# A change to a kernel

A Trainium2 kernel in raw Bass. Each change is traced through the code before it is run; then its result is given, and at the end why.

## The inputs

From the reference program:

~~~python
D_MODEL = 1024
BATCH = 1
SEQ = 256
DEPTH = 1
MLA_HEADS = 8
MLA_Q_RANK = 384
MLA_KV_RANK = 256
MLA_NOPE = 64
MLA_ROPE = 32
MLA_V = 64
MLA_SCALE = 1.0 / math.sqrt(MLA_NOPE + MLA_ROPE)
ROPE_THETA = 10000.0
FOX_HEADS = 8
FOX_DIM = 64
FOX_SCALE = 1.0 / math.sqrt(FOX_DIM)
D_FF = 2816
CONV_WIDTH = 3
BLOCK_Q = 128
EPS = 1e-6
N_ADA = 6
IN_SPLITS = (
    MLA_Q_RANK,
    MLA_KV_RANK,
    MLA_ROPE,
    FOX_HEADS * FOX_DIM,
    FOX_HEADS * FOX_DIM,
    FOX_HEADS * FOX_DIM,
    FOX_HEADS,
    D_MODEL,
    D_MODEL,
)
D_IN = sum(IN_SPLITS)
IN_OFFSETS = tuple(int(v) for v in np.cumsum(IN_SPLITS)[:-1])
D_MIX = D_MODEL
D_CONV = D_MIX // 2
D_ATTN = D_MIX - D_CONV
CONV_GROUPS = 8
HEAD_DIM = 64
V_DIM = 2 * HEAD_DIM
N_HEADS = D_ATTN // V_DIM
Q_WIDTH = N_HEADS * 2 * HEAD_DIM
D_IN_2 = 3 * D_CONV + 2 * Q_WIDTH + N_HEADS * V_DIM
Q_BLOCK = 128
N_EXPERT_GROUPS = 4
EXPERTS_PER_GROUP = 8
TOP_K = 2
D_EXPERT = D_MODEL // 2
_drawn_inputs = setup_inputs
def setup_inputs(seed=0):
    out = dict(first_inputs(seed))
    for name, value in second_inputs(seed + 1).items():
        if name != "x":
            out[name + "_2"] = value
    return out
def setup_inputs(seed=0):
    import zlib
    import numpy as np
    out = dict(_drawn_inputs(seed))
    spreads = {}
    factors = {'q_norm_g': 3.365,
     'kv_norm_g': 2.671,
     'conv_b': 3.641,
     'q_norm_g_2': 2.728,
     'k_norm_g_2': 3.502,
     'lambda_k2_2': 3.998,
     'conv_out_g_2': 11.115,
     'attn_subln_g_2': 12.358,
     'ffn_norm_g_2': 5.17}
    for name, (base, spread) in spreads.items():
        noise = np.random.default_rng([zlib.crc32(name.encode()), seed]).standard_normal(out[name].shape)
        drawn = base * np.exp(spread * noise) if base else spread * noise
        out[name] = __import__('jax').numpy.asarray(drawn.astype(out[name].dtype))
    for name, factor in factors.items():
        out[name] = (out[name] * factor).astype(out[name].dtype)
    return out
~~~

## The kernel

This version passes the check below. Parts that the changes do not touch are left out, as marked.

~~~python
import math
from contextlib import ExitStack
import numpy as np
import concourse.bass as bass
from concourse import mybir
F32 = mybir.dt.float32
F32R = mybir.dt.float32r
I32 = mybir.dt.int32
ALU = mybir.AluOpType
ACT = mybir.ActivationFunctionType
AX_X = mybir.AxisListType.X
P = 128
SEQ = 256
TT = SEQ // P
D = 1024
KD = D // P
EPS = 1e-6
# ... lines 18 to 29 left out
D_CONV = 512
# ... lines 31 to 40 left out
CHUNK = 2 * 520
CHUNKS = 4
ROW = {}
# ... lines 44 to 52 left out
XT_BASE = {0: 0, 1: 4, 2: 4 + KD, 4: 4 + 3 * KD}
SQ_BASE = {0: 0, 1: KD, 2: 2 * KD}
IN_BASE = {0: 0, 1: KD, 3: 2 * KD}
# ... lines 56 to 64 left out
def build(nc, t, out):
    ctx = ExitStack()
    sems = {}
    def S(name):
        if name not in sems:
            sems[name] = ctx.enter_context(nc.semaphore(name))
        return sems[name]
    def sb(name, shape, dt=F32):
        return ctx.enter_context(nc.sbuf_tensor(name, shape, dt))
    with ctx:
        ps = ctx.enter_context(nc.psum_tensor("ps", [P, 8, 512], F32))
        ring = sb("ring", [P, RING1, SLOT])
        work = sb("work", [P, 2 * SLOT])
        with nc.sbuf_tensor("wl", [P, CHUNKS, CHUNK], F32R) as wl:
            pass
        slot6 = sb("slot6", [P, SLOT])
        with nc.sbuf_tensor("wh", [P, CHUNKS, CHUNK], F32R) as wh:
            pass
        slot3 = sb("slot3", [P, SLOT])
        with nc.sbuf_tensor("hL", [P, KD, SEQ], F32R) as hL:
            pass
        slot7a = sb("slot7a", [P, KD * SEQ])
        hH = sb("hH", [P, KD, SEQ], F32R)
        aH = sb("aH", [P, 12, SEQ], F32R)
        aL = sb("aL", [P, 12, SEQ], F32R)
        xT = sb("xT", [P, KD, SEQ])
        wa = sb("wa", [P, 3072])
        wb = sb("wb", [P, 4096])
        wc = sb("wc", [P, 1920])
        colT = sb("colT", [P, 3 * P])
        adaT = sb("adaT", [P, 6 * KD])
        cact = sb("cact", [P, KD])
        c_rows = sb("c_rows", [KD, P])
        scale_m = sb("scale_m", [P, KD])
        scale_f = sb("scale_f", [P, KD])
# ... lines 100 to 105 stand in the diff
        tri, ones = tri_ones[:, 0:P], tri_ones[:, P:2 * P]
        mask = sb("mask", [P, 3 * P])
        minus_half = sb("minus_half", [P, 16])
        invf = sb("invf", [P, HALF])
# ... lines 110 to 114 left out
        ms = sb("ms", [P, 16])
        rstd = sb("rstd", [P, 16])
# ... lines 117 to 122 left out
        nFT = sb("nFT", [HEADS, SEQ])
# ... lines 124 to 132 left out
        rows = wc[:, 0:3 * P].rearrange("p (i n) -> p i n", i=3)
        ada_rows = (wc[:, 3 * P:3 * P + 512], flatE[:, 0:512], wc[:, 3 * P:3 * P + 512])
        x_tok = wa[:, 0:TT * D].rearrange("p (t d) -> p t d", t=TT)
        n_sq = wb[:, 0:KD * SEQ].rearrange("p (k n) -> p k n", k=KD)
        n_t = wb[:, KD * SEQ:2 * KD * SEQ].rearrange("p (k n) -> p k n", k=KD)
        n_row = wc[:, 1152:1152 + SEQ]
        CKQ = Q_RANK + KV_RANK + ROPE
        cqkv = wc[:, 0:TT * CKQ].rearrange("p (t n) -> p t n", t=TT)
# ... lines 141 to 145 left out
        v_tok = wb[:, 3072:4096].rearrange("p (t n) -> p t n", t=TT)
        rope_tmp = wc[:, 1408:1920].rearrange("p (i n) -> p i n", i=2)
        sig = flatE[:, 0:4096].rearrange("p (m n) -> p m n", m=16)
        qT = flatE[:, 4096:6144].rearrange("p (h n) -> p h n", h=HEADS)
# ... lines 150 to 155 stand in the diff
            i = (a - 2 * HEADS) % 4
            return prob[:, i, :] if i < 3 else wa[:, 1024:1024 + 3 * P]
        yF = wb[:, 0:2048].rearrange("p (m n) -> p m n", m=KD)
        conv = flatE[:, 0:2048].rearrange("p (b m n) -> p b m n", b=2, m=4)
        actF = flatE[:, 2048:3072].rearrange("p (b m n) -> p b m n", b=2, m=2)
        q2 = wa[:, 0:1024].rearrange("p (t n) -> p t n", t=TT)
        k2 = wa[:, 1024:2048].rearrange("p (t n) -> p t n", t=TT)
        v2 = wa[:, 2048:3072].rearrange("p (t n) -> p t n", t=TT)
# ... lines 164 to 166 left out
        cz = wb[:, 2048:3072].rearrange("p (m n) -> p m n", m=4)
# ... lines 168 to 172 left out
        squares_junk = wa[:, 1408:1408 + SEQ].rearrange("p (t n) -> p t n", t=TT)
# ... lines 174 to 209 left out
        def rows_of(w, c0, n, k0=0, kn=None):
# ... lines 211 to 213 left out
        def item(name, kn, n, srcs, per_chunk, acc=None):
# ... lines 215 to 242 left out
        for i, acc in enumerate((2, 0, 0, 0)):
# ... lines 244 to 264 left out
        for nm, c, acc in (("q2", 3, 0), ("k2", 4, 2), ("v2", 5, 0), ("xc", 0, 2), ("cg", 2, 0), ("bg", 1, 0)):
# ... lines 266 to 268 left out
        IT = {}
        n_chunk = n_ada = 0
        loaded = [0] * 8
        for i, it in enumerate(items):
# ... lines 273 to 297 left out
        def _(sp):
            def load_rows():
                n_rows = 0
                sp.wait_ge(S("row_steps"), 1)
                def row_dma(r, src, c0=0, n=P):
                    i, p0 = divmod(r, P)
                    k = src.shape[0]
                    sp.dma_start(rows[p0:p0 + k, i, c0:c0 + n], src).then_inc(S("rows_loaded"), 16)
# ... lines 306 to 321 left out
            for i, it in enumerate(items):
                if i == RING1:
                    load_rows()
                if i >= RING1:
                    before = items[i - RING1]
                    if before["chunks"]:
                        sp.wait_ge(S("chunk_low"), before["c1"])
                    else:
                        sp.wait_ge(S("ada_used"), before["ada"])
                for c0, n, src in it["srcs"]:
                    sp.dma_start(slot_view(it)[:, :, c0:c0 + n], src).then_inc(S(f"slot{it['slot']}_loaded"), 16)
            def expert(w, e, c0, n):
                return w[e][:, c0:c0 + n] if isinstance(e, int) else w[bass.ds(e, 1)].rearrange("e p n -> (e p) n")[:, c0:c0 + n]
            def load(i, w, e, k0, kn, width, name):
                sp.dma_start(slot(i)[:, k0 * width:(k0 + kn) * width], expert(w, e, k0 * width, kn * width)).then_inc(S(name), 16)
            def load_half7(dst, e, k0):
                sp.dma_start(dst, expert(w_gate, e, D_EXP * k0, D_EXP * 4)).then_inc(S("slot7_loaded"), 16)
# ... lines 339 to 364 left out
            for i in sorted(last, key=lambda i: last[i]["c1"]):
                sp.wait_ge(S("chunk_low"), last[i]["c1"])
# ... lines 367 to 373 left out
            sp.wait_ge(S("chunk_used"), n_chunk)
# ... lines 375 to 420 left out
        def _(pool):
            chain = [0]
            def link(ins):
                chain[0] += 1
                ins.then_inc(S("pool_chain"), 1)
                pool.wait_ge(S("pool_chain"), chain[0])
# ... lines 427 to 445 left out
            def power(name, n, count=1):
                pool.wait_ge(S(f"{name}_ms"), count)
                nc.gpsimd.tensor_tensor(rstd[:, 0:n], ms[:, 0:n], minus_half[:, 0:n], ALU.pow)\
# ... lines 449 to 452 left out
            power("norm", TT, 3)
            pool.wait_ge(S("norm_ms"), 4)
            nc.gpsimd.tensor_tensor(rstd[:, TT:2 * TT], ms[:, TT:2 * TT], minus_half[:, 0:TT], ALU.pow)\
# ... lines 456 to 461 stand in the diff
                    .then_inc(S("sub_rstd"), 1)
            power("cv", 16)
            power("norm", TT, 5)
        @block.scalar
        def _(act):
            chain = [0]
            def link(ins):
                chain[0] += 1
                ins.then_inc(S("act_chain"), 1)
                act.wait_ge(S("act_chain"), chain[0])
            def split(name, a=0, b=None):
                it = IT[name]
                for ci in range(a, len(it["chunks"]) if b is None else b):
                    c = it["c0"] + ci
                    if ci == 0:
                        act.wait_ge(S(f"slot{it['slot']}_loaded"), it["loaded"])
                    if c >= CHUNKS:
                        act.wait_ge(S("chunk_used"), c - CHUNKS + 1)
                    src, n = raw_chunk(it, ci)
                    nc.scalar.activation(wh[:, c % CHUNKS, 0:n], src, ACT.Copy).then_inc(S("chunk_high"), 1)
            def done(name):
                act.wait_ge(S("chunk_used"), IT[name]["c1"])
# ... lines 484 to 493 left out
            def norm_square(n, k, ready):
                act.wait_ge(S("xT_ready"), ready)
                nc.scalar.activation(n_sq[:, k, :], xT[:, k, :], ACT.Square).then_inc(S("norm_sq"), 1)
# ... lines 497 to 499 left out
            def norm_high(n, shift, k0=0, k1=KD):
                for k in range(k0, k1):
                    act.wait_ge(S("norm_t"), IN_BASE[n] + k + 1)
                    if shift is None:
                        ins = nc.scalar.activation(hH[:, k, :], n_t[:, k, :], ACT.Copy)
                    else:
                        ins = nc.scalar.activation(hH[:, k, :], n_t[:, k, :], ACT.Identity, bias=shift[:, k:k + 1])
                    ins.then_inc(S("norm_high"), 1)
# ... lines 508 to 511 left out
            nc.scalar.activation(trig[:, 4], trig[:, 2], ACT.Sin, scale=0.5).then_inc(S("rope_steps"), 1)
# ... lines 513 to 526 left out
            for i in range(2):
                nc.scalar.activation(fqT[:, 2 * i:2 * i + 2, :].rearrange("p a b -> p (a b)"), ps[:, IT["fq"]["acc"] + i, :],
                                     ACT.Copy, scale=FOX_SCALE).then_inc(S("fq_out"), 1)
# ... lines 530 to 532 left out
            for i in range(2):
                nc.scalar.activation(fkT[:, 2 * i:2 * i + 2, :].rearrange("p a b -> p (a b)"), ps[:, IT["fk"]["acc"] + i, :],
                                     ACT.Copy).then_inc(S("fk_out"), 1)
# ... lines 536 to 549 left out
            def uq_out(i):
                for tt in range(TT):
                    nc.scalar.activation(q_tok[:, tt, 4 * i:4 * i + 4, :].rearrange("p h n -> p (h n)"),
                                         ps[:, IT[f"uq{i}"]["acc"] + tt, 0:384], ACT.Copy).then_inc(S("uq_out"), 1)
            def ukv_out(i):
                for tt in range(TT):
# ... lines 556 to 558 left out
                    nc.scalar.activation(v_tok[:, tt, 256 * i:256 * i + 256].rearrange("p (h n) -> p h n", h=4),
                                         kv[:, :, NOPE:NOPE + VDIM], ACT.Copy).then_inc(S("ukv_out"), 1)
# ... lines 561 to 570 left out
            def gate_out(j):
# ... lines 572 to 574 left out
                for i in range(2):
                    nc.scalar.activation(sig[:, 4 * j + 2 * i:4 * j + 2 * i + 2, :].rearrange("p a b -> p (a b)"),
                                         ps[:, IT[f"g{j}"]["acc"] + i, :], ACT.Copy).then_inc(S("gate_out"), 1)
            split("g1", 0, 2)
            gate_out(0)
            for i in range(4):
                act.wait_ge(S("k_turned"), i + 1)
                nc.scalar.activation(kT[0:QK, 2 * i:2 * i + 2, :].rearrange("p a b -> p (a b)"), ps[0:QK, 6 + i % 2, :],
                                     ACT.Copy).then_inc(S("kT_out"), 1)
# ... lines 584 to 589 left out
            def turn_out(a):
# ... lines 591 to 593 left out
                nc.scalar.activation(pT[:, a % 2, :], ps[:, 4, 0:3 * P], ACT.Copy).then_inc(S("att_pT"), 1)
            def o_high(j):
                act.wait_ge(S("att_pv"), 2 * j + 2)
                nc.scalar.activation(aH[:, (j + 4) % 8, :], ps[:, 5 + j % 2, 0:SEQ], ACT.Copy).then_inc(S("o_high"), 1)
# ... lines 598 to 620 left out
            for m in range(KD):
# ... lines 622 to 624 left out
                nc.scalar.activation(hH[:, m, :], yF[:, m, :], ACT.Copy).then_inc(S("y_high"), 1)
# ... lines 626 to 630 left out
            def conv_first(j):
                done(f"up{j}")
                if j >= 2:
                    act.wait_ge(S("act_f"), j - 1)
# ... lines 635 to 643 left out
            def ff_high(j):
                act.wait_ge(S("act_f"), j + 1)
                if j >= UP_A:
                    act.wait_ge(S("chunk_used"), IT["dn2"]["c1"])
                k = 2 * j if j < UP_A else 2 * (j - UP_A)
                nc.scalar.activation(aH[:, k:k + 2, :], actF[:, j % 2], ACT.Copy).then_inc(S("ff_high"), 1)
# ... lines 650 to 664 left out
            for j in range(UP_A + 2, 11):
                after_up(j - 2, f"up{j}")
            after_up(9, "dn3")
            after_up(10, "dn4")
# ... lines 669 to 679 stand in the diff
            split("xc", 0, 2)
            act.wait_ge(S("k2_out"), 2)
            act.wait_ge(S("q2_ms"), 1)
            nc.scalar.activation(sq2, k2, ACT.Square).then_inc(S("k2_sq"), 1)
# ... lines 684 to 691 stand in the diff
            done("xc")
            for i in range(2):
                nc.scalar.activation(cz[:, 2 * i:2 * i + 2, :].rearrange("p a b -> p (a b)"), ps[:, IT["xc"]["acc"] + i, :],
                                     ACT.Copy).then_inc(S("xc_out"), 1)
            for i in range(2):
                act.wait_ge(S("k2_turned"), i + 1)
                nc.scalar.activation(kT2[:, 2 * i:2 * i + 2, :].rearrange("p a b -> p (a b)"), ps[:, 6 + i, :], ACT.Copy,
                                     scale=colT[:, ROW["kg2"]:ROW["kg2"] + 1]).then_inc(S("kT2_out"), 1)
# ... lines 700 to 705 stand in the diff
            w2c = ROW["conv_w2"]
            def squares_o2(h):
                act.wait_ge(S("o2_out"), h + 1)
                if h:
# ... lines 710 to 713 left out
            def high_o2(h):
                act.wait_ge(S("o2_turned"), h + 1)
                nc.scalar.activation(aH[:, 4 + h, :], ps[:, 5, 256 * (h % 2):256 * (h % 2) + 256], ACT.Copy,
                                     scale=sub8[:, 0:1]).then_inc(S("mix_high"), 1)
            exps(N1)
            exps(N1 + 1)
            for st in range(N2):
# ... lines 721 to 723 left out
                elif 5 <= st < 7:
# ... lines 725 to 746 left out
            for m in range(4):
                act.wait_ge(S("mixF"), m + 1)
                nc.scalar.activation(aH[:, m, :], cy[:, m, :], ACT.Copy).then_inc(S("mix_high"), 1)
# ... lines 750 to 757 left out
            act.wait_ge(S("norm_rstd"), 5)
            for i in range(4):
                hf, tt = divmod(i, 2)
                nc.scalar.activation(hnH[:, tt, 512 * hf:512 * hf + 512], ps[:, 2 * tt + hf, :], ACT.Copy,
                                     scale=rstd[:, tt:tt + 1]).then_inc(S("hn_high"), 1)
# ... lines 763 to 766 left out
            def gather_out(count):
                for i in range(4):
                    act.wait_ge(S("gathered"), count + (i + 1))
                    for kk in range(2):
                        g2 = ROW["ffn_g2"] + 2 * i + kk
                        ins = nc.scalar.activation(xg[:, 2 * i + kk, :], ps[:, 6 + i % 2, SEQ * kk:SEQ * kk + SEQ], ACT.Copy,
                                                   scale=colT[:, g2:g2 + 1])
# ... lines 774 to 777 left out
            with act.Fori(0, n) as p:
                with act.Fori(0, TURNS) as g:
                    turn = p * TURNS + g
                    act.wait_ge(S("put_turned"), turn + 1)
                    nc.scalar.activation(putT.rearrange("p a b -> p (a b)"), ps[:, 5, :], ACT.Copy).then_inc(S("putT_out"), 1)
                    for r in range(2):
# ... lines 784 to 786 left out
                        nc.scalar.activation(eactT.rearrange("p a b -> p (a b)"), ps[:, 2, :], ACT.Copy).then_inc(S("e_actT"), 1)
# ... lines 788 to 793 left out
        def _(pe):
            def mm(o_, l, r, start, stop):
                return nc.tensor.matmul(o_, l, r, start=start, stop=stop, skip_group_check=True)
            def chunk(name, ci, xh, xl, by_token, banks=None, first=True, last=True, ready=None):
                it = IT[name]
                n = it["n"]
                b0 = it["acc"] if banks is None else banks
                main = n if n > 520 else min(n, 512)
                k0, kn = it["chunks"][ci]
                c = it["c0"] + ci
                pe.wait_ge(S("chunk_low"), c + 1)
                for kk in range(kn):
                    k = k0 + kk
                    if ready is not None:
                        pe.wait_ge(S(ready[0]), ready[1][k])
                    st, sp_ = first and k == 0, last and k == it["kn"] - 1
                    h = wh[:, c % CHUNKS, kk * n:(kk + 1) * n]
                    l = wl[:, c % CHUNKS, kk * n:(kk + 1) * n]
                    if by_token:
                        for tt in range(TT):
                            ts = slice(tt * P, tt * P + P)
                            o_ = ps[:, b0 + tt, 0:main]
                            mm(o_, xh[:, k, ts], h[:, 0:main], st, False)
                            mm(o_, xl[:, k, ts], h[:, 0:main], False, False)
                            ins = mm(o_, xh[:, k, ts], l[:, 0:main], False, sp_)
                            if n > main:
                                o_ = ps[:, 4, tt * (n - main):(tt + 1) * (n - main)]
                                mm(o_, xh[:, k, ts], h[:, main:n], st and tt == 0, False)
                                mm(o_, xl[:, k, ts], h[:, main:n], False, False)
                                ins = mm(o_, xh[:, k, ts], l[:, main:n], False, sp_)
                    else:
                        for m in range(n // P):
                            cs = slice(m * P, m * P + P)
                            o_ = ps[:, b0 + m // 2, 256 * (m % 2):256 * (m % 2) + 256]
                            mm(o_, h[:, cs], xh[:, k, :], st and m % 2 == 0, False)
                            mm(o_, h[:, cs], xl[:, k, :], False, False)
                            ins = mm(o_, l[:, cs], xh[:, k, :], False, sp_)
                ins.then_inc(S("chunk_used"), 1)
            def linear(name, xh, xl, by_token, banks=None, first=True, last=True, ready=None):
                for ci in range(len(IT[name]["chunks"])):
                    chunk(name, ci, xh, xl, by_token, banks, first, last, ready)
            def ada_part(third, i):
                it = IT[f"ada{third}{i}"]
                pe.wait_ge(S(f"slot{it['slot']}_loaded"), it["loaded"])
                w = slot_view(it)
                for kk in range(2):
                    k = 2 * i + kk
                    for q in range(4):
                        ins = mm(ps[32 * q:32 * q + 1, 7, :], cact[:, k:k + 1], w[:, kk, 512 * q:512 * q + 512],
                                 k == 0, k == KD - 1)
                ins.then_inc(S("ada_used"), 1)
            def ada_turn(third):
                pe.wait_ge(S("ada_row"), third + 1)
# ... lines 847 to 865 stand in the diff
                    ins = mm(ps[:, bank, c0 + tt * P:c0 + tt * P + P], src[:, tt:tt + 1].to_broadcast([P, P]), ident[:],
                             c0 == 0 and tt == 0, True)
                ins.then_inc(S("norm_bc"), 1)
# ... lines 869 to 876 left out
            for i in range(4):
                for kk in range(2):
                    for tt in range(TT):
                        k = 2 * i + kk
                        ins = nc.tensor.transpose(ps[:, 1 + i, 256 * kk + P * tt:256 * kk + P * tt + P],
# ... lines 882 to 905 left out
            for j in range(5):
                for tt in range(TT):
                    src = cqkv[:, tt, j * P:j * P + P]
# ... lines 909 to 936 left out
            for i in range(4):
                for src, bank, sem, free in ((q_tok, 4, "q_turned", "qT_out"), (k_tok, 6, "k_turned", "kT_out")):
# ... lines 939 to 946 left out
                    ins.then_inc(S(sem), 1)
            def scores(a):
# ... lines 949 to 951 left out
                for tt, (c0, n) in enumerate(((0, P), (P, 2 * P))):
                    o_ = ps[:, 2 + a % 2, c0:c0 + n]
# ... lines 954 to 1009 left out
            linear("of1", aH[:, 4:8], aL[:, 4:8], False)
            y_low = ("y_low", [1] * 4 + [2] * 4)
            pe.wait_ge(S("y_ready"), 2)
            linear("wo0", hH, hL, False, ready=y_low)
            pe.wait_ge(S("y_ready"), 4)
            linear("wo1", hH, hL, False)
            norm_sums(1, 2, 4)
            norm_spread("norm_rstd", 2, rstd, 5)
            for j in range(UP_A):
                if j >= 2:
                    pe.wait_ge(S("act_f"), j - 1)
                linear(f"up{j}", hH, hL, False, ready=("norm_in", [IN_BASE[1] + k + 1 for k in range(KD)]) if j == 0 else None)
            for i in range(3):
                pe.wait_ge(S("ff_low"), 2 * i + 2)
                linear(f"dn{i}", aH[:, 4 * i:4 * i + 4], aL[:, 4 * i:4 * i + 4], False, 4, i == 0, False)
            for j in range(UP_A, 11):
                pe.wait_ge(S("act_f"), j - 1)
                linear(f"up{j}", hH, hL, False)
# ... lines 1028 to 1041 stand in the diff
            mm(ps[:, 4, 0:2], ones, lam[:, 0:2], True, True).then_inc(S("lam_steps"), 1)
            pe.wait_ge(S("k2_out"), 2)
            linear("xc", hH, hL, False)
# ... lines 1045 to 1050 stand in the diff
                            h = 2 * i + hh
                            ins = nc.tensor.transpose(ps[:, bank + i, 256 * hh + P * tt:256 * hh + P * tt + P],
                                                      src[:, tt, h * P:h * P + P], ident[:])
                    ins.then_inc(S(sem), 1)
# ... lines 1055 to 1079 left out
            def values2(h):
# ... lines 1081 to 1086 left out
                mm(ps[:, 6 + h % 2, P:2 * P], pT[:, h % 2, 2 * P:3 * P], v2[:, 1, vs], False, True).then_inc(S("diff_pv"), 1)
            pe.wait_ge(S("v2_out"), 2)
            pe.wait_ge(S("xc_out"), 2)
# ... lines 1090 to 1136 left out
            for i in range(4):
                for j in range(4):
                    k = 4 * (i % 2) + j
                    if i < 2:
                        pe.wait_ge(S("xT_ready"), XT_BASE[4] + max(k + 1, 2))
# ... lines 1142 to 1156 left out
            def gather(turn, first=False):
                pe.wait_ge(S("pick_half"), turn * 2 + 2)
                for i in range(4):
# ... lines 1160 to 1165 left out
                    for kk in range(2):
                        k = 2 * i + kk
                        o_ = ps[:, 6 + i % 2, 256 * kk:256 * kk + 256]
# ... lines 1169 to 1232 left out
        def _(dve):
            chain = [0]
            V = nc.vector
            def link(ins):
                chain[0] += 1
                ins.then_inc(S("dve_chain"), 1)
                dve.wait_ge(S("dve_chain"), chain[0])
            def split(name, a=0, b=None):
                it = IT[name]
                for ci in range(a, len(it["chunks"]) if b is None else b):
                    c = it["c0"] + ci
                    dve.wait_ge(S("chunk_high"), c + 1)
                    src, n = raw_chunk(it, ci)
                    V.tensor_tensor(wl[:, c % CHUNKS, 0:n], src, wh[:, c % CHUNKS, 0:n].bitcast(F32), ALU.subtract)\
                        .then_inc(S("chunk_low"), 1)
            def done(name):
                dve.wait_ge(S("chunk_used"), IT[name]["c1"])
            def mean_sq(dst, src, width, sem):
                V.tensor_scalar(dst, src, 1.0 / width, EPS, ALU.mult, ALU.add).then_inc(S(sem), 1)
            def norm_mean(n, count, bank):
                rows_n = 2 if n == 2 else 1
                dve.wait_ge(S("norm_sum"), count)
                V.tensor_copy(n_row[0:rows_n, :], ps[0:rows_n, bank, 0:SEQ]).then_inc(S("norm_row"), 1)
                dve.wait_ge(S("norm_turned"), count)
                cols = ps[:, bank, SEQ:SEQ + rows_n * TT].rearrange("p (t r) -> p r t", t=TT)
                mean_sq(ms[:, 0:TT], cols[:, 0, :], D, "norm_ms")
                return cols
            def norm_apply(n, bc, scale, shift):
                def low(k):
                    dve.wait_ge(S("norm_high"), IN_BASE[n] + k + 1)
                    if shift is None:
                        ins = V.tensor_tensor(hL[:, k, :], n_t[:, k, :], hH[:, k, :].bitcast(F32), ALU.subtract)
                    else:
                        ins = V.scalar_tensor_tensor(out=hL[:, k, :], in0=n_t[:, k, :], scalar=shift[:, k:k + 1],
                                                     in1=hH[:, k, :].bitcast(F32), op0=ALU.add, op1=ALU.subtract)
                    ins.then_inc(S("norm_in"), 1)
                for k in range(KD):
                    V.scalar_tensor_tensor(out=n_t[:, k, :], in0=xT[:, k, :], scalar=scale[:, k:k + 1], in1=bc,
                                           op0=ALU.mult, op1=ALU.mult).then_inc(S("norm_t"), 1)
                    if k >= 2:
                        low(k - 2)
                low(KD - 2)
                low(KD - 1)
# ... lines 1276 to 1278 left out
            V.memset(wc[:, 0:3 * P + 512], 0.0).then_inc(S("row_steps"), 1)
# ... lines 1280 to 1315 left out
            V.tensor_scalar(trig[:, 4], trig[:, 1], -2.0, 1.0, ALU.mult, ALU.add).then_inc(S("rope_steps"), 1)
# ... lines 1317 to 1320 left out
            def ada_out(third):
                dve.wait_ge(S("ada_turned"), third + 1)
                src = ps[:, 6, :].rearrange("p (s q r) -> p q s r", s=4, q=4)[:, :, :, 0]
                dst = adaT[:, 16 * third:16 * third + 16].rearrange("p (q s) -> p q s", q=4)
# ... lines 1325 to 1333 left out
            dve.wait_ge(S("norm_bc"), 1)
# ... lines 1335 to 1337 left out
            for tt in range(TT):
                V.tensor_copy(cqkv[:, tt, 0:Q_RANK], ps[:, IT["cq"]["acc"] + tt, 0:Q_RANK]).then_inc(S("lat_copied"), 1)
            split("fq", 0, 2)
            done("ckv")
            for tt in range(TT):
                V.tensor_copy(cqkv[:, tt, Q_RANK:CKQ], ps[:, IT["ckv"]["acc"] + tt, 0:CKQ - Q_RANK]).then_inc(S("lat_copied"), 1)
# ... lines 1344 to 1363 left out
            for tt in range(TT):
                V.tensor_copy(fv_tok[:, tt, :], ps[:, IT["fv"]["acc"] + tt, :]).then_inc(S("fv_out"), 1)
            for j in range(5):
                dve.wait_ge(S("lat_high"), min(2 * (j // 2) + 2, 5))
                g = colT[:, ROW["q_g"] + j:ROW["q_g"] + j + 1]
                V.scalar_tensor_tensor(out=aL[:, j, :], in0=ps[:, 4 + j // 2, 256 * (j % 2):256 * (j % 2) + 256], scalar=g,
                                       in1=aH[:, j, :].bitcast(F32), op0=ALU.mult, op1=ALU.subtract).then_inc(S("lat_low"), 1)
            dve.wait_ge(S("logf_steps"), 2)
            V.tensor_tensor(fz[:, 2], fz[:, 0], fz[:, 1], ALU.subtract).then_inc(S("logf_steps"), 1)
# ... lines 1373 to 1412 left out
            def logits_in(a):
# ... lines 1414 to 1420 left out
                src = ps[:, 2 + a % 2, 0:3 * P]
# ... lines 1422 to 1443 left out
            def o_low(j):
                dve.wait_ge(S("o_high"), j + 1)
                V.tensor_tensor(aL[:, (j + 4) % 8, :], ps[:, 5 + j % 2, 0:SEQ], aH[:, (j + 4) % 8, :].bitcast(F32),
                                ALU.subtract).then_inc(S("o_low"), 1)
# ... lines 1448 to 1463 left out
            def o_proj(name, i):
                done(f"{name}{i}")
                for j in range(2):
                    m = 4 * i + 2 * j
                    dve.wait_ge(S("sig_ready"), i + 1 + (2 if name == "of" else 0))
                    src = ps[:, IT[f"{name}{i}"]["acc"] + j, :].rearrange("p (a b) -> p a b", a=2)
                    if name == "om":
                        V.tensor_tensor(yF[:, m:m + 2, :], sig[:, m:m + 2, :], src, ALU.mult).then_inc(S("om_out"), 1)
# ... lines 1472 to 1484 left out
            for i in range(2):
# ... lines 1486 to 1488 left out
                V.tensor_tensor(hL[:, 4 * i:4 * i + 4, :], yF[:, 4 * i:4 * i + 4, :], hH[:, 4 * i:4 * i + 4, :].bitcast(F32),
                                ALU.subtract).then_inc(S("y_low"), 1)
            split("wo1")
            def residual(m, src, scale, sem):
                V.scalar_tensor_tensor(out=xT[:, m, :], in0=src, scalar=scale, in1=xT[:, m, :], op0=ALU.mult, op1=ALU.add)\
                    .then_inc(S(sem), 1)
# ... lines 1495 to 1504 left out
            dve.wait_ge(S("norm_bc"), 2)
            norm_apply(1, ps[:, 5, 0:SEQ], scale_f, adaT[:, SH_F:SH_F + KD])
            def conv_rest(j):
                dve.wait_ge(S("conv_1"), 4 * j + 4)
                for tap, row in ((1, "conv_w1"), (2, "conv_w0")):
                    for m in range(4):
                        tile = 2 * j + m if m < 2 else FT + 2 * j + m - 2
                        src = ps[:, IT[f"up{j}"]["acc"] + m // 2, 256 * (m % 2):256 * (m % 2) + 256 - tap]
# ... lines 1513 to 1518 left out
            def act_mul(j):
# ... lines 1520 to 1522 left out
                V.tensor_tensor(actF[:, j % 2], conv[:, j % 2, 0:2, :], conv[:, j % 2, 2:4, :], ALU.mult).then_inc(S("act_f"), 1)
# ... lines 1524 to 1542 left out
            split(f"up{UP_A + 1}")
            for j in range(UP_A + 2, 11):
                after_up(j - 2, f"up{j}")
            after_up(9, "dn3")
# ... lines 1547 to 1582 stand in the diff
                                rstd[:, 0:n].unsqueeze(2).to_broadcast([P, n, width]), ALU.mult).then_inc(S(sem), 1)
            def mean_o2(h):
                dve.wait_ge(S("sub_sq"), TT * h + TT)
                mean_sq(ms[:, TT * h:TT * h + TT], ssq_o[:, h, :], V2, "sub_ms")
            def norm_o2(h):
                dve.wait_ge(S("sub_rstd"), h + 1)
                v = o2[:, :, h * V2:h * V2 + V2]
                V.tensor_tensor(v, v, rstd[:, TT * h:TT * h + TT].unsqueeze(2).to_broadcast([P, TT, V2]), ALU.mult)\
                    .then_inc(S("sub_n"), 1)
            def low_o2(h):
                dve.wait_ge(S("mix_high"), h + 1)
# ... lines 1594 to 1600 stand in the diff
            tok_norm("q2", q2, qn, HEAD2, 16, "qn")
            split("xc", 0, 2)
            tok_sum("k2", HEAD2, 16)
            split("xc", 2)
            tok_norm("k2", k2, kn, HEAD2, 16, "kn")
            split("cg")
            dve.wait_ge(S("lam_steps"), 3)
            link(V.tensor_tensor(lam[:, 5:6], lam[:, 3:4], lam[:, 2:3], ALU.subtract))
            link(V.tensor_scalar(lam[:, 5:6], lam[:, 5:6], LAM_INIT, None, ALU.subtract))
# ... lines 1610 to 1632 left out
            def taps(tap):
                for m in range(4):
                    dve.wait_ge(S("cy_1"), m + 1)
                    v = cy[:, m, tap:SEQ]
                    col = w2c + 4 * (2 - tap) + m
                    ins = V.scalar_tensor_tensor(out=v, in0=cz[:, m, 0:SEQ - tap], scalar=colT[:, col:col + 1], in1=v,
                                                 op0=ALU.mult, op1=ALU.add)
# ... lines 1640 to 1645 left out
            for st in range(N2):
                h = st // 2
                if st % 2:
                    diff_p(h)
                    dve.wait_ge(S("diff_p"), h + 1)
                if st == N2 - 1:
                    taps(1)
# ... lines 1653 to 1659 stand in the diff
                                        cz[:, 2 * i:2 * i + 2, :], ALU.mult).then_inc(S("cg_out"), 1)
                if st + 2 < N2:
                    logits_in(N1 + st + 2)
                if 1 <= st < 5:
                    split("bg", st - 1, st)
                elif 5 <= st < 7:
# ... lines 1666 to 1679 left out
            done("bg")
            for i in range(2):
                v = cy[:, 2 * i:2 * i + 2, :]
                V.tensor_tensor(v, v, ps[:, IT["bg"]["acc"] + i, :].rearrange("p (a b) -> p a b", a=2), ALU.mult)\
                    .then_inc(S("cy_ready"), 1)
            split("w2o_attn", 2, 3)
            o2_out(N_HEADS2 - 1)
            low_o2(2)
            mean_o2(3)
# ... lines 1689 to 1695 stand in the diff
            for m in range(4):
                V.scalar_tensor_tensor(out=cy[:, m, :], in0=cy[:, m, :],
                                       scalar=colT[:, ROW["conv_out_g2"] + m:ROW["conv_out_g2"] + m + 1],
                                       in1=ps[:, 6 + m // 2, 256 * (m % 2):256 * (m % 2) + 256],
                                       op0=ALU.mult, op1=ALU.mult).then_inc(S("mixF"), 1)
            for m in range(4):
                dve.wait_ge(S("mix_high"), N_HEADS2 + m + 1)
                V.tensor_tensor(aL[:, m, :], cy[:, m, :], aH[:, m, :].bitcast(F32), ALU.subtract).then_inc(S("mix_low"), 1)
            split("w2o_conv", 2)
            done("w2o_conv")
            for m in range(KD):
                V.tensor_tensor(xT[:, m, :], ps[:, m // 2, 256 * (m % 2):256 * (m % 2) + 256], xT[:, m, :], ALU.add)\
                    .then_inc(S("xT_ready"), 1)
            dve.wait_ge(S("row_sq"), 4)
            halves = ssq[:, 0:4].rearrange("p (t h) -> p t h", t=TT)
            link(V.tensor_tensor(ms[:, 0:TT], halves[:, :, 0], halves[:, :, 1], ALU.add))
            mean_sq(ms[:, 0:TT], ms[:, 0:TT], D, "norm_ms")
            def low_tokens(i):
# ... lines 1714 to 1717 left out
                V.scalar_tensor_tensor(out=hnL[:, tt, cs], in0=y_acc[:, tt, cs], scalar=rstd[:, tt:tt + 1],
                                       in1=hnH[:, tt, cs].bitcast(F32), op0=ALU.mult, op1=ALU.subtract).then_inc(S("hn_low"), 1)
            dve.wait_ge(S("norm_rstd"), 5)
# ... lines 1721 to 1741 left out
            V.tensor_tensor(sel, etmp.unsqueeze(2).to_broadcast([P, TT, GROUPS, EPG]), gw, ALU.mult).then_inc(S("sel"), 1)
            V.tensor_tensor(ed, m2, m1, ALU.subtract).then_inc(S("e_shift"), 1)
            V.tensor_tensor(gtmp, gl, wide(gmax, GROUPS), ALU.subtract).then_inc(S("g_shift"), 1)
# ... lines 1745 to 1793 left out
            with dve.Fori(0, n) as p:
                with dve.Fori(0, TURNS) as g:
                    turn = p * TURNS + g
                    for r in range(2):
# ... lines 1798 to 1806 left out
                        for i in range(4):
# ... lines 1808 to 1811 left out
                            V.tensor_tensor(v, v, ps[:, 6 + i % 2, :], ALU.add).then_inc(S("y_sum"), 1)
                V.tensor_scalar(slot_no[:], slot_no[:], float(CAP), None, ALU.add).then_inc(S("slot_next"), 1)
# ... lines 1814 to 1840 left out
~~~

## The check

Each version is built for the chip and then run in the instruction-level simulator with its race detector on. The run must end, and the outputs must be finite and agree with the reference within bounds. A version can fail by a data race, a semaphore race, a deadlock, NaN or inf, wrong values, a read of memory that it has not written, or a refusal by the build. The simulator fills memory that was never written with NaN and refuses most reads of bytes that still belong to an earlier tile.

## Change 1, to the kernel above

~~~diff
--- before.py
+++ after.py
@@ -100,6 +100,8 @@
         scale_2 = sb("scale_2", [P, KD])
         gain_sq = sb("gain_sq", [P, KD, 2])
         r12 = sb("r12", [P, TT])
+        r12_sq = sb("r12_sq", [P, TT])
+        eps_r = sb("eps_r", [P, TT])
         ssq_o = sb("ssq_o", [P, N_HEADS2, TT])
         ident = sb("ident", [P, P])
         tri_ones = sb("tri_ones", [P, 2 * P])
@@ -150,6 +152,7 @@
         kT = flatE[:, 6144:8192].rearrange("p (h n) -> p h n", h=HEADS)
         prob = wc[:, 0:1152].rearrange("p (b n) -> p b n", b=3)
         pT = wc[:, 1152:1920].rearrange("p (b n) -> p b n", b=2)
+        r12_sq_b = wc[:, 1408:1408 + SEQ]
         def prob_of(a):
             if a < 2 * HEADS:
                 return prob[:, a % 3, :]
@@ -456,6 +459,11 @@
                 .then_inc(S("norm_rstd"), 1)
             power("q2", 16)
             power("k2", 16)
+            pool.wait_ge(S("r12_out"), 1)
+            for i in range(2):
+                pool.wait_ge(S("xc_out"), i + 1)
+                nc.gpsimd.tensor_tensor(cz[:, 2 * i:2 * i + 2, :], cz[:, 2 * i:2 * i + 2, :],
+                                        r12_sq_b.unsqueeze(1).to_broadcast([P, 2, SEQ]), ALU.mult).then_inc(S("xc_scaled"), 1)
             for h in range(N_HEADS2):
                 pool.wait_ge(S("sub_ms"), h + 1)
                 nc.gpsimd.tensor_tensor(rstd[:, TT * h:TT * h + TT], ms[:, TT * h:TT * h + TT], minus_half[:, 0:TT], ALU.pow)\
@@ -669,11 +677,14 @@
             split("dn5")
             split("q2", 0, 2)
             for k in range(KD):
+                act.wait_ge(S("xT_ready"), XT_BASE[2] + k + 1)
+                nc.scalar.activation(hH[:, k, :], xT[:, k, :], ACT.Copy, scale=scale_2[:, k:k + 1]).then_inc(S("norm_high"), 1)
                 norm_square(2, k, XT_BASE[2] + k + 1)
             split("q2", 2)
-            norm_high(3, None)
             split("k2")
             split("v2", 0, 2)
+            act.wait_ge(S("norm_bc"), 4)
+            nc.scalar.activation(r12_sq_b, ps[:, 5, 0:SEQ], ACT.Copy).then_inc(S("r12_out"), 1)
             act.wait_ge(S("q2_out"), 2)
             nc.scalar.activation(sq2, q2, ACT.Square).then_inc(S("q2_sq"), 1)
             split("v2", 2)
@@ -684,8 +695,10 @@
             split("xc", 2)
             split("cg", 0, 2)
             done("v2")
+            act.wait_ge(S("norm_r12"), 1)
             for tt in range(TT):
-                nc.scalar.activation(v2[:, tt, :], ps[:, IT["v2"]["acc"] + tt, :], ACT.Copy).then_inc(S("v2_out"), 1)
+                nc.scalar.activation(v2[:, tt, :], ps[:, IT["v2"]["acc"] + tt, :], ACT.Copy, scale=r12[:, tt:tt + 1])\
+                    .then_inc(S("v2_out"), 1)
             act.wait_ge(S("lam_steps"), 2)
             nc.scalar.activation(lam[:, 2:4], ps[:, 4, 0:2], ACT.Exp).then_inc(S("lam_steps"), 1)
             split("cg", 2)
@@ -700,6 +713,8 @@
             N2 = 2 * N_HEADS2
             def turn_out2(h):
                 act.wait_ge(S("diff_turned"), h + 1)
+                if h == 0:
+                    act.wait_ge(S("xc_scaled"), 2)
                 if h >= 2:
                     act.wait_ge(S("diff_pv"), h - 1)
                 nc.scalar.activation(pT[:, h % 2, :], ps[:, 4, 0:3 * P], ACT.Copy).then_inc(S("diff_pT"), 1)
@@ -847,19 +862,24 @@
                 for s in range(4):
                     ins = nc.tensor.transpose(ps[:, 6, s * P:s * P + P], ada_rows[third][:, s * P:s * P + P], ident[:])
                 ins.then_inc(S("ada_turned"), 1)
-            def norm_sums(n, count, bank):
+            def norm_totals(n, bank):
                 rows_n = 2 if n == 2 else 1
                 for k in range(KD):
                     pe.wait_ge(S("norm_sq"), SQ_BASE[n] + k + 1)
                     ins = mm(ps[0:rows_n, bank, 0:SEQ], gain_sq[:, k, :] if n == 2 else ones[:, 0:1], n_sq[:, k, :],
                              k == 0, k == KD - 1)
                 ins.then_inc(S("norm_sum"), 1)
+            def norm_columns(n, count, bank):
+                rows_n = 2 if n == 2 else 1
                 pe.wait_ge(S("norm_row"), count)
                 for tt in range(TT):
                     c0 = SEQ + rows_n * tt
                     ins = nc.tensor.transpose(ps[:, bank, c0:c0 + rows_n], n_row[0:rows_n, tt * P:tt * P + P],
                                               ident[0:rows_n, 0:rows_n])
                 ins.then_inc(S("norm_turned"), 1)
+            def norm_sums(n, count, bank):
+                norm_totals(n, bank)
+                norm_columns(n, count, bank)
             def norm_spread(ready, count, src, bank, c0=0):
                 pe.wait_ge(S(ready), count)
                 for tt in range(TT):
@@ -1028,14 +1048,35 @@
             for i in range(3, 6):
                 pe.wait_ge(S("ff_low"), min(2 * i + 2, 11))
                 k = 4 * (i - 3)
-                linear(f"dn{i}", aH[:, k:k + 4], aL[:, k:k + 4], False, 4, False, i == 5)
-            pe.wait_ge(S("act_f"), 11)
-            norm_sums(2, 3, 2)
-            norm_spread("norm_rstd", 3, rstd, 3)
-            norm_spread("norm_r12", 1, r12, 3, SEQ)
-            linear("q2", hH, hL, True, ready=("norm_in", [IN_BASE[3] + k + 1 for k in range(KD)]))
-            pe.wait_ge(S("xT_ready"), XT_BASE[4])
-            linear("k2", hH, hL, True)
+                if i < 5:
+                    linear(f"dn{i}", aH[:, k:k + 4], aL[:, k:k + 4], False, 4, False, False)
+            it = IT["dn5"]
+            pe.wait_ge(S("chunk_low"), it["c1"])
+            for m in range(KD):
+                o_ = ps[:, 4 + m // 2, 256 * (m % 2):256 * (m % 2) + 256]
+                for kk in range(2):
+                    h = wh[:, (it["c0"] + kk) % CHUNKS, m * P:m * P + P]
+                    l = wl[:, (it["c0"] + kk) % CHUNKS, m * P:m * P + P]
+                    mm(o_, h, aH[:, 8 + kk, :], False, False)
+                    mm(o_, h, aL[:, 8 + kk, :], False, False)
+                    ins = mm(o_, l, aH[:, 8 + kk, :], False, kk == 1)
+                    if m == KD - 1:
+                        ins.then_inc(S("chunk_used"), 1)
+                if m % 2 and m < KD - 1:
+                    ins.then_inc(S("down_bank"), 1)
+            in_2 = ("norm_in", [IN_BASE[3] + k + 1 for k in range(KD)])
+            chunk("q2", 0, hH, hL, True, ready=in_2)
+            chunk("q2", 1, hH, hL, True, ready=in_2)
+            chunk("q2", 2, hH, hL, True, ready=in_2)
+            norm_totals(2, 6)
+            chunk("q2", 3, hH, hL, True, ready=in_2)
+            norm_columns(2, 3, 6)
+            chunk("k2", 0, hH, hL, True)
+            chunk("k2", 1, hH, hL, True)
+            norm_spread("norm_rstd", 3, rstd, 7)
+            norm_spread("norm_r12", 1, r12_sq, 5)
+            chunk("k2", 2, hH, hL, True)
+            chunk("k2", 3, hH, hL, True)
             pe.wait_ge(S("q2_out"), 2)
             linear("v2", hH, hL, True)
             pe.wait_ge(S("lam_steps"), 1)
@@ -1045,6 +1086,10 @@
             pe.wait_ge(S("lam_steps"), 3)
             for src, bank, ready, sem in ((qn, 4, "qn", "q2_turned"), (kn, 6, "kn", "k2_turned")):
                 pe.wait_ge(S(ready), 1)
+                if bank == 4:
+                    pe.wait_ge(S("r12_out"), 1)
+                else:
+                    pe.wait_ge(S("xT_ready"), XT_BASE[4])
                 for i in range(2):
                     for hh in range(2):
                         for tt in range(TT):
@@ -1547,36 +1592,59 @@
             after_up(10, "dn4")
             split("dn5")
             split("q2", 0, 2)
-            done("dn5")
+            def low_2(k):
+                dve.wait_ge(S("norm_high"), IN_BASE[3] + k + 1)
+                V.scalar_tensor_tensor(out=hL[:, k, :], in0=xT[:, k, :], scalar=scale_2[:, k:k + 1],
+                                       in1=hH[:, k, :].bitcast(F32), op0=ALU.mult, op1=ALU.subtract).then_inc(S("norm_in"), 1)
             for m in range(KD):
+                if m == KD - 2:
+                    done("dn5")
+                elif m % 2 == 0:
+                    dve.wait_ge(S("down_bank"), m // 2 + 1)
                 residual(m, ps[:, 4 + m // 2, 256 * (m % 2):256 * (m % 2) + 256], adaT[:, G_F + m:G_F + m + 1], "xT_ready")
-            cols = norm_mean(2, 3, 2)
-            split("q2", 2, 3)
+                if m >= 1:
+                    low_2(m - 1)
+            low_2(KD - 1)
+            split("q2", 2)
+            split("k2", 0, 1)
+            dve.wait_ge(S("norm_sum"), 3)
+            V.tensor_copy(n_row[0:2, :], ps[0:2, 6, 0:SEQ]).then_inc(S("norm_row"), 1)
+            dve.wait_ge(S("norm_turned"), 3)
+            cols = ps[:, 6, SEQ:SEQ + 2 * TT].rearrange("p (t r) -> p r t", t=TT)
+            mean_sq(ms[:, 0:TT], cols[:, 0, :], D, "norm_ms")
+            split("k2", 1, 2)
             dve.wait_ge(S("norm_rstd"), 3)
             link(V.tensor_tensor(ssq[:, 0:TT], cols[:, 1, :], rstd[:, 0:TT], ALU.mult))
             link(V.tensor_tensor(ssq[:, 0:TT], ssq[:, 0:TT], rstd[:, 0:TT], ALU.mult))
             mean_sq(ms[:, TT:2 * TT], ssq[:, 0:TT], D, "norm_ms")
-            split("q2", 3)
+            dve.wait_ge(S("norm_ms"), 4)
+            V.scalar_tensor_tensor(out=eps_r[:], in0=ms[:, 0:TT], scalar=EPS, in1=ms[:, TT:2 * TT], op0=ALU.mult, op1=ALU.mult)
             dve.wait_ge(S("norm_rstd"), 4)
-            V.tensor_tensor(r12[:], rstd[:, 0:TT], rstd[:, TT:2 * TT], ALU.mult).then_inc(S("norm_r12"), 1)
+            link(V.tensor_tensor(r12[:], rstd[:, 0:TT], rstd[:, TT:2 * TT], ALU.mult))
+            V.tensor_tensor(r12_sq[:], r12[:], r12[:], ALU.mult).then_inc(S("norm_r12"), 1)
+            def tok_out(name, dst):
+                done(name)
+                for tt in range(TT):
+                    V.tensor_copy(dst[:, tt, :], ps[:, IT[name]["acc"] + tt, :]).then_inc(S(f"{name}_out"), 1)
+            tok_out("q2", q2)
+            split("k2", 2)
             dve.wait_ge(S("norm_bc"), 4)
-            norm_apply(3, ps[:, 3, SEQ:2 * SEQ], scale_2, None)
             for k in range(KD):
                 V.scalar_tensor_tensor(out=xT[:, k, :], in0=xT[:, k, :], scalar=colT[:, ROW["fin_g"] + k:ROW["fin_g"] + k + 1],
-                                       in1=ps[:, 3, 0:SEQ], op0=ALU.mult, op1=ALU.mult).then_inc(S("xT_ready"), 1)
+                                       in1=ps[:, 7, 0:SEQ], op0=ALU.mult, op1=ALU.mult).then_inc(S("xT_ready"), 1)
             V.tensor_scalar(qg8[:], colT[:, ROW["qg2"]:ROW["qg2"] + 1], HEAD2 ** -0.5, None, ALU.mult)
             V.tensor_scalar(sub8[:], colT[:, ROW["subln"]:ROW["subln"] + 1], 1.0 - LAM_INIT, None, ALU.mult)
             lr = colT[:, ROW["lam"]:ROW["lam"] + 4].rearrange("p (a b) -> p a b", b=2)
             V.tensor_tensor(lam[:, 0:2], lr[:, :, 0], lr[:, :, 1], ALU.mult).then_inc(S("lam_steps"), 1)
-            split("k2")
-            def tok_out(name, dst):
-                done(name)
+            def mean_sq_of(dst, src, n, width, sem):
                 for tt in range(TT):
-                    V.tensor_copy(dst[:, tt, :], ps[:, IT[name]["acc"] + tt, :]).then_inc(S(f"{name}_out"), 1)
+                    ins = V.tensor_scalar(dst[:, n * tt:n * tt + n], src[:, n * tt:n * tt + n], 1.0 / width, eps_r[:, tt:tt + 1],
+                                          ALU.mult, ALU.add)
+                ins.then_inc(S(sem), 1)
             def tok_sum(name, width, n):
                 dve.wait_ge(S(f"{name}_sq"), 1)
                 link(V.tensor_reduce(ms[:, 0:n], sq2.rearrange("p t (h n) -> p (t h) n", n=width), AX_X, ALU.add))
-                mean_sq(ms[:, 0:n], ms[:, 0:n], width, f"{name}_ms")
+                mean_sq_of(ms, ms, n // TT, width, f"{name}_ms")
             def tok_norm(name, src, dst, width, n, sem):
                 dve.wait_ge(S(f"{name}_rstd"), 1)
                 V.tensor_tensor(dst.rearrange("p t (h n) -> p (t h) n", n=width), src.rearrange("p t (h n) -> p (t h) n", n=width),
@@ -1594,7 +1662,6 @@
                 V.scalar_tensor_tensor(out=aL[:, 4 + h, :], in0=ps[:, 5, 256 * (h % 2):256 * (h % 2) + 256], scalar=sub8[:, 0:1],
                                        in1=aH[:, 4 + h, :].bitcast(F32), op0=ALU.mult, op1=ALU.subtract)\
                     .then_inc(S("mix_low"), 1)
-            tok_out("q2", q2)
             tok_sum("q2", HEAD2, 16)
             split("v2")
             tok_out("k2", k2)
@@ -1653,7 +1720,7 @@
                     taps(2)
                 if st == 4:
                     done("cg")
-                    dve.wait_ge(S("xc_out"), 2)
+                    dve.wait_ge(S("xc_scaled"), 2)
                     for i in range(2):
                         V.tensor_tensor(cz[:, 2 * i:2 * i + 2, :],
                                         ps[:, IT["cg"]["acc"] + i, :].rearrange("p (a b) -> p a b", a=2),
@@ -1689,7 +1756,7 @@
             norm_o2(3)
             split("w2o_attn", 3)
             dve.wait_ge(S("cv_sum"), 1)
-            mean_sq(ms[:, 0:16], ps[:, 6, 0:16], D_CONV // 8, "cv_ms")
+            mean_sq_of(ms, ps[:, 6, :], 8, D_CONV // 8, "cv_ms")
             low_o2(3)
             split("w2o_conv", 0, 2)
             dve.wait_ge(S("cv_bc"), 1)
~~~

### Trace

1. Inventory, in diff order.
   - New SBUF tensors `r12_sq` and `eps_r`, each [128,2].
   - New view `r12_sq_b = wc[:, 1408:1664]`.
   - Pool scales `cz` after `power("k2", 16)`; new semaphore `xc_scaled`.
   - ACT writes `hH` from raw `xT*scale_2`, drops `norm_high(3, None)`, copies bank 5 to `r12_sq_b` (`r12_out`), scales `v2` by `r12`, and makes `turn_out2(0)` wait on `xc_scaled`.
   - PE splits `norm_sums`, writes dn5 bank by bank (`down_bank`), moves norm sums to bank 6 and spreads to banks 7 and 5, drops the `act_f` 11 and early `xT_ready` waits, and adds waits before the q2/k2 transposes.
   - DVE pipelines residual with `low_2`, forms `eps_r` and `r12_sq`, moves `tok_out("q2")` earlier, and uses `mean_sq_of` for q2, k2 and cv.

2. dn5. The loop hard-codes two chunks of one k-tile each. `D_FF` 2816 is 22 tiles; dn0 to dn4 take 20, so dn5 has 2. With n=1024 and CHUNK=1040 one k fits per chunk, so `(it["c0"] + kk) % CHUNKS` and `m*P` address the right weights. `chunk_used` rises by 1 at kk=0 and at kk=1, both at m=7: total 2, as before. The kk=0 increment comes after the last use of chunk 0.

3. Does the early residual collide with PE? `down_bank` rises at m=1, 3, 5, on the last matmul of banks 4, 5, 6. DVE waits 1, 2, 3 at m=0, 2, 4, then `done("dn5")` at m=6 for bank 7. At m=0 DVE reads bank 4 while PE is at bank 5 or beyond. Matmuls complete in program order, per the Trainium skill's TensorE page, so each increment covers its whole bank.

4. Can `hH` be overwritten while up10 still reads it? ACT's write at k=0 waits `xT_ready` 13 (base 12), which follows `down_bank` 1, which follows up10 on PE. The write of `hL` waits `norm_high` 17. Both are ordered.

5. Residual handshake. DVE: residual 0, residual 1, `low_2(0)` waiting 17; ACT gives 17 after `xT_ready` 13. Middle, m=4: residual 4, then `low_2(3)` waits 20, given after 16 residual increments. Last: `low_2(7)` waits 24, after `xT_ready` 20. ACT never needs anything from `low_2` inside its loop, so there is no cycle. The xT read in `low_2` is ordered through ACT's wait on that same residual.

6. Removed `act_f` 11: q2 writes banks 0 and 1, which late up results may have used. PE still waits `ff_low` `min(12, 11)` = 11 at i=5; the printed `ff_high(j)` waits `act_f` j+1, and its low part must follow it. Closed by that wait.

7. Chunk ring, for a hang. Let q0 be q2's first chunk; q2, k2 and v2 have four chunks each.
   - q2 0,1 need `chunk_used` of dn4's last two; q2 2,3 need dn5's two, complete before DVE leaves residual 6.
   - DVE splits q2 2,3 and k2 0, then waits `norm_sum` 3. PE needs q2 0 to 2 and all norm squares: available.
   - `n_row` copied, PE does q2 3 and the transposes; `norm_ms` 3 lets Pool produce `norm_rstd` 3.
   - DVE splits k2 1 (ACT needs q2 1 used), then reaches `norm_ms` 4, `norm_rstd` 4 and `norm_r12` 1.
   - PE runs k2 0,1 and spreads to banks 7 and 5, giving `norm_bc` 4.
   - ACT before its `norm_bc` 4 wait has split v2 0,1, needing k2 0,1 used: PE does both before the spreads.
   - DVE's `split("k2", 2)` needs ACT's k2 2,3, needing q2 2,3 used. No cycle.

8. PSUM banks. Bank 6 is overwritten by `norm_totals` only after all eight `norm_sq`, hence after all residual reads, which also frees banks 5 and 7. DVE's read of `cols` ends before `norm_r12`. Bank 5: ACT reads it, and q2 transposes (banks 4, 5) wait `r12_out`. Bank 7: DVE reads it for `xT`, and k2 transposes wait `xT_ready` 28 = `XT_BASE[4]`. k2 writes banks 2 and 3, no longer holding norm data, so the earlier wait is not needed there. v2 waits `q2_out` 2 for banks 0 and 1.

9. Does `r12_sq_b` get overwritten while Pool reads it? `n_row` ends at 1408 and `prob` at 1152; `pT[:,0]` covers 1152 to 1536 and `pT[:,1]` 1536 to 1920. The first second-half pT write is `turn_out2(0)`, held by `xc_scaled` 2. Pool has waited `r12_out`. Where `sq2` lies is in left-out lines; nothing printed puts it over 1408.

10. Pool order: `k2_ms`, `r12_out` and each `xc_out` come before `turn_out2(0)` on ACT, so that wait cannot starve. DVE's product with `cg` now waits `xc_scaled` 2. Operands are SBUF only, legal for GpSimd.

11. Values. Raw projections lack r12. For q2/k2, `(s/w + EPS*ms0*ms1)^-0.5` equals r12 times the true factor, since 1/r12² = ms0·ms1 and `eps_r` holds EPS times that. v2 is token-major, so `r12[:, tt:tt+1]` is per partition. `cz` receives r12² for xc·cg before the taps mix tokens; bg's remaining r12 cancels in the group norm with `eps_r`. Is the 8-by-token split right? For q2 `(t h)` gives columns 0–7 and 8–15. For cv the layout of bank 6 columns is in left-out lines.

12. New reads. `eps_r` has no increment, but the following linked op on the in-order Vector queue is waited on before its first use, well later; `r12_sq` is covered by `norm_r12`. `scale_2` read by ACT was computed long before, where the lines are left out; ACT's `xT_ready` waits follow DVE. In `mean_sq_of` a per-partition scalar beside an immediate is a form the engine takes; the two halves are disjoint and the last op increments. `rstd[:, 0:2]` is not rewritten before `q2_ms`, which DVE gives after `norm_bc` 4, so the spread is safe.

13. Forecast: no fault found. The riskiest access is Pool's read of `r12_sq_b` under the pT bytes, closed by `act.wait_ge(S("xc_scaled"), 2)`; the bank 5 and 7 reuse is closed by the `r12_out` and `xT_ready` waits. What remains open is aliasing and column layout in left-out lines. A pass is expected.

Verdict before the run: it passes the check (chance of passing: 82 in 100).

### Result

The version passed the check. It also gave the right result on a Trainium2 chip.

## Why change 1 passed

A near version failed with a data race:

~~~text
PsumBankConflict: PSUM bank conflict (core 0): Activation READ(ps) and the earlier DVE READ(ps) both use PSUM bank 7, partitions 0-31, and nothing orders them: the earlier instruction is DVE instruction #526 and engine Activation is only synchronized with DVE instructions through #514.
[cut]
~~~

From that version to this one:

~~~diff
--- before.py
+++ after.py
@@ -685,5 +685,5 @@
             split("v2", 0, 2)
             act.wait_ge(S("norm_bc"), 4)
-            nc.scalar.activation(r12_sq_b, ps[:, 7, SEQ:2 * SEQ], ACT.Copy).then_inc(S("r12_out"), 1)
+            nc.scalar.activation(r12_sq_b, ps[:, 5, 0:SEQ], ACT.Copy).then_inc(S("r12_out"), 1)
             act.wait_ge(S("q2_out"), 2)
             nc.scalar.activation(sq2, q2, ACT.Square).then_inc(S("q2_sq"), 1)
@@ -1075,5 +1075,5 @@
             chunk("k2", 1, hH, hL, True)
             norm_spread("norm_rstd", 3, rstd, 7)
-            norm_spread("norm_r12", 1, r12_sq, 7, SEQ)
+            norm_spread("norm_r12", 1, r12_sq, 5)
             chunk("k2", 2, hH, hL, True)
             chunk("k2", 3, hH, hL, True)
@@ -1087,7 +1087,8 @@
             for src, bank, ready, sem in ((qn, 4, "qn", "q2_turned"), (kn, 6, "kn", "k2_turned")):
                 pe.wait_ge(S(ready), 1)
-                if bank == 6:
+                if bank == 4:
+                    pe.wait_ge(S("r12_out"), 1)
+                else:
                     pe.wait_ge(S("xT_ready"), XT_BASE[4])
-                    pe.wait_ge(S("r12_out"), 1)
                 for i in range(2):
                     for hh in range(2):
~~~

The place most easily broken is where two engines read the broadcasts at once. After `norm_bc` reaches 4, DVE reads `ps[:, 7, 0:SEQ]` for the eight `xT` products, while ACT copies `r12_sq_b`. Neither waits for the other.

The near version wrote both broadcasts into bank 7, the second through `norm_spread("norm_r12", 1, r12_sq, 7, SEQ)`. ACT read the upper half of that bank beside DVE's reads of the lower half, and the message reports this read-read pair on bank 7. ACT's only tie to DVE there is `norm_bc`, which follows `norm_r12`. Likely #514 is the `r12_sq` product and #526 the last `xT` product: two copies, two splits and eight products make twelve, if waits take no number.

The rule is the Trainium skill's PSUM page and the message together: two engines must not access one bank and quadrant at the same time, reads included, even at disjoint columns.

Here `norm_spread("norm_r12", 1, r12_sq, 5)` gives ACT its own bank. DVE's earlier residual reads of bank 5 precede that spread through `xT_ready` and `norm_sq`. The q2 transposes, which write banks 4 and 5, wait `r12_out` 1; the k2 transposes, in banks 6 and 7, wait `XT_BASE[4]`.

The trace in hindsight. The forecast was right. Step 8 decided it: it puts ACT's read in bank 5 and DVE's in bank 7, each with the line that guards reuse by PE. It never says that the two reads run unordered, so that sharing a bank would be the fault; step 13 ranks the pT bytes first instead.

Step 5 is false in "after 16 residual increments": `xT_ready` is 16, of which this loop gave four, on `XT_BASE[2]` = 12. Step 8 is false in "only after all eight `norm_sq`": `norm_totals` waits one `norm_sq` per matmul, so its first write to bank 6 needs only the first. That write is safe because `chunk("q2", 2, ...)` before it has waited for `norm_in` 22, which follows residuals 0 to 5. Steps 6, 9, 11 and 12 rested in part on left-out lines; the pass settles their doubts about aliasing and the cv column layout for the simulator, and the chip gave the right result too.

To carry over. When a change gives two engines broadcasts from PSUM to read after the same semaphore, check that the reads lie in different banks (or quadrants) or are ordered, even if both only read and their columns are disjoint.
